# A change to a kernel

A Trainium2 kernel in raw Bass. Each change is traced through the code before it is run; then its result is given, and at the end why.

## The inputs

From the reference program:

~~~python
D_MODEL = 1024
BATCH = 1
SEQ = 256
DEPTH = 2
HEAD_DIM = 64
HEADS_PER_GROUP = 4
GROUP_WIDTH = HEADS_PER_GROUP * HEAD_DIM
N_MIXERS = 4
D_MIX = N_MIXERS * GROUP_WIDTH
MLA_Q_RANK = 192
MLA_KV_RANK = 128
MLA_NOPE_DIM = HEAD_DIM
MLA_ROPE_DIM = 32
MLA_V_DIM = HEAD_DIM
ROPE_THETA = 10000.0
Q_BLOCK = 128
MOBA_BLOCK = 256
MOBA_TOPK = 3
MOBA_Q_CHUNK = 32
CONV_WIDTH = 31
NUM_BUCKETS = 32
MAX_DISTANCE = 1024
NORM_EPS = 1e-6
COLS_MLA = MLA_Q_RANK + MLA_KV_RANK + MLA_ROPE_DIM
COLS_SB = 3 * GROUP_WIDTH
COLS_MOBA = 3 * GROUP_WIDTH
COLS_CONV = 2 * GROUP_WIDTH
COLS_GATE = D_MIX
D_IN_PROJ = COLS_MLA + COLS_SB + COLS_MOBA + COLS_CONV + COLS_GATE
SPLITS = [COLS_MLA, COLS_MLA + COLS_SB, COLS_MLA + COLS_SB + COLS_MOBA,
          COLS_MLA + COLS_SB + COLS_MOBA + COLS_CONV]
CHUNK = 64
N_MIXERS_2 = 2
GLA_HEADS = 4
GLA_DK = D_MODEL // 2
GLA_DV = D_MODEL
GLA_DK_HEAD = GLA_DK // GLA_HEADS
GLA_DV_HEAD = GLA_DV // GLA_HEADS
GLA_GATE_RANK = 16
MAX_REL = 128
def setup_inputs(seed=0):
    out = dict(first_inputs(seed))
    for name, value in second_inputs(seed + 1).items():
        if name != "x":
            out[name + "_2"] = value
    return out
def setup_inputs(seed=0):
    import zlib
    import numpy as np
    out = dict(_drawn_inputs(seed))
    spreads = {}
    factors = {'mla_q_norm_g': 5.222,
     'mla_kv_norm_g': 2.984,
     'conv_ln_b': 3.386,
     'gla_b_gk_2': 7.111,
     'gla_g_norm_2': 23.59,
     'att_b_in_2': 7.52,
     'att_rel_bias_2': 5.903}
    for name, (base, spread) in spreads.items():
        noise = np.random.default_rng([zlib.crc32(name.encode()), seed]).standard_normal(out[name].shape)
        drawn = base * np.exp(spread * noise) if base else spread * noise
        out[name] = __import__('jax').numpy.asarray(drawn.astype(out[name].dtype))
    for name, factor in factors.items():
        out[name] = (out[name] * factor).astype(out[name].dtype)
    return out
~~~

## The kernel

This version passes the check below. Parts that the changes do not touch are left out, as marked.

~~~python
from contextlib import ExitStack
import math
import concourse.bass as bass
from concourse import mybir
import numpy as np
F32 = mybir.dt.float32
U32 = mybir.dt.uint32
I32 = mybir.dt.int32
ALU = mybir.AluOpType
ACT = mybir.ActivationFunctionType
P = 128
S = 256
NT = S // P
D = 1024
KC = D // P
DEPTH = 2
EPS = 1e-6
ROOT_GUESS = 0x5F3759DF
H = 4
HD = 64
QR, KVR, RD = 192, 128, 32
MLA_IN = QR + KVR + RD
QD = HD + RD
# ... lines 24 to 28 left out
NEG = -3.0e38
UNIT = 2048
SLOTS = 6
W1 = 18
A1 = 12
U1 = W1 + A1
T1 = U1 // SLOTS
ORDER = "wwwawwawwawawawa" "wawawawa" "wwawwa"
W_AT = [n for n, c in enumerate(ORDER) if c == "w"]
A_AT = [n for n, c in enumerate(ORDER) if c == "a"]
assert (len(W_AT), len(A_AT)) == (W1, A1)
(U_MLA0, U_MLA1, U_CA, U_CG, U_BQ, U_BK, U_V0, U_V1, U_CQ, U_CK, U_G0, U_G1, U_G2, U_G3,
 U_O0, U_O1, U_O2, U_O3) = W_AT
U_GATE = (U_G0, U_G1, U_G2, U_G3)
C_PRE, C_QG, C_KVG, C_DWW, C_DWB, C_LNG, C_LNB, C_PWB = 0, 8, 10, 11, 73, 75, 77, 79
NCOL = 81
M_UQ, M_UKV, M_PW = 0, 768, 1280
NSMALL = 1792
# ... lines 47 to 56 left out
B_ADA, B_LNG, B_LNB, B_GN, B_QK = 0, 64, 88, 112, 120
# ... lines 58 to 60 left out
NG = 16 + AG
N_GLA = DEPTH * U1
# ... lines 63 to 65 left out
SEVEN = GROUPS - 1
GW_AT = [w + w // 2 for w in range(12)] + [NG - 4 + w for w in range(4)]
GA_AT = [3 * a + 2 for a in range(6)] + [18 + a for a in range(AG - 6)]
ADA_1 = [N_GLA + n for n in GA_AT] + [N_FF0 + 3 + 3 * g for g in range(SEVEN - 1)] + [N_FF0 + 2 + 3 * (SEVEN - 1)]
# ... lines 70 to 74 left out
        self.sem, self.per = sem, per
    def at(self, layer, k):
        return layer * self.per + k if self.per else k
class Chain:
    def __init__(self, eng, sem):
        self.eng, self.sem, self.n = eng, sem, 0
    def do(self, ins):
        ins.then_inc(self.sem, 1)
        self.n += 1
    def pass_waits(self):
        self.eng.sem_inc(self.sem, 1)
        self.n += 1
    def sync(self, back=0):
        self.eng.wait_ge(self.sem, self.n - back)
def build(nc, x, units, cols, small, post_g, consts, onehot, rel_bias, ccol, crow_in, colb_in, ada_rows,
          ln_rows, low_in, gk_in, att_line, v_row, out):
    with ExitStack() as ctx:
        def sb(name, shape, dt=F32):
            return ctx.enter_context(nc.sbuf_tensor(name, shape, dt))
        def sem(name):
            return ctx.enter_context(nc.semaphore(name))
        def event(name, per):
            return Event(sem(name), per)
# ... lines 98 to 105 stand in the diff
        ZB = ((G[2], 0, 512), (G[3], 512, 512), (A[0], 1024, 256), (A[1], 1280, 256))
        ZPOS = (0, 2, 1, 3)
        zeros = sb("zeros", [P, 512], mybir.dt.bfloat16)
        raw = sb("raw", [P, SLOTS, UNIT])
        xt = sb("xt", [P, NT, D])
        xs = sb("xs", [P, NT, D])
        hT = sb("hT", [P, KC, S])
        gateT = sb("gateT", [P, KC, S])
        yT = sb("yT", [P, KC, S])
        ada = sb("ada", [P, 2 * D])
        acc = sb("acc", [P, DEPTH, 4 * KC])
# ... lines 117 to 135 left out
        guess = sb("guess", [P, 8], I32)
        nt0 = sb("nt0", [P, 8])
        nt1 = sb("nt1", [P, 8])
        rs = sb("rs", [P, 8])
        probs = sb("probs", [P, 2, 384])
        probsT = sb("probsT", [P, 2, 384])
        mx = sb("mx", [P, 2, 2])
        nm = sb("nm", [P, 2, 2])
        rsum = sb("rsum", [P, 2, 2])
        rinv = sb("rinv", [P, 2, 2])
        bst = sb("bst", [P, NT, 12])
# ... lines 147 to 153 stand in the diff
        wgk = sb("wgk", [17, GLA])
        arena = sb("arena", [P, ARENA])
        def views(offset=0):
            at = [offset]
            def view(*dims):
                n = math.prod(dims)
                assert at[0] + n <= ARENA, "the arena is full"
                v = arena[:, at[0]:at[0] + n]
                at[0] += n
                names = "abcd"[:len(dims)]
                if len(dims) == 1:
                    return v
                return v.rearrange(f"p ({' '.join(names)}) -> p {' '.join(names)}", **dict(zip(names, dims)))
            return view
# ... lines 168 to 170 left out
        gb = view1(D)
# ... lines 172 to 176 left out
        kn = view1(NT, H, QD)
        va = view1(NT, H, HD)
        qT = view1(H, S)
        kT = view1(H, S)
        rt = view1(4, NT, H, 16)
        qkB = view1(2, 2, S)
        qkC = view1(2, 2, S)
        vBC = view1(NT, 2 * GW)
        spl = view1(1536)
        lbeta = view1(1536)
        nl = view1(1536)
        th = view1(2, S)
        xg = view1(2, TAPS - 1 + S)
        cacc = view1(2, S)
# ... lines 191 to 196 stand in the diff
        shsc = view2(4 * KC)
        ucoef = view2(4, 2, KC)
        ytmp = view2(NT, D)
        stay = 3 * D + 2 * D + 4 * KC + 8 * KC + NT * D
        view3 = views(stay)
# ... lines 202 to 226 left out
        used = [sem(f"used{i}") for i in range(SLOTS)]
# ... lines 228 to 231 left out
        layer_in, sm_in, gb_in = event("layer_in", 16), event("sm_in", 16), event("gb_in", 16)
        act_step, dve_step = sem("act_step"), sem("dve_step")
# ... lines 234 to 265 left out
        ptp_ready, pt_ready, pv_ready = (event(n, 8) for n in ("ptp_ready", "pt_ready", "pv_ready"))
        osb_ready = event("osb_ready", 1)
        y_ready = event("y_ready", 5)
        conv_ready = event("conv_ready", 2)
# ... lines 270 to 282 stand in the diff
        us_act, us_dve = event("us_act", 3 * KC // 2), event("us_dve", KC // 2)
        xn_ready, xu_ready = event("xn_ready", 2), event("xu_ready", 1)
# ... lines 285 to 311 left out
        mix_tsum = four(flat(xs))
        MIX_SUMS = [four(flat((ytmp, gateT)[u % 2])) for u in range(7)]
# ... lines 314 to 318 left out
        MIX_OUT += [[gateT[:, 2 * u + c].rearrange("p (t n) -> p t n", t=NT) for c in range(2)] for u in range(2)]
        mix_tmp = [b[:, 0:384].rearrange("p (i n) -> p i n", i=3) for b in (
            ken.rearrange("p t h d -> p (t h d)"), cum.rearrange("p h s -> p (h s)"))]
        msum_ready, mtsum_ready, mix_drained = (sem(n) for n in ("msum_ready", "mtsum_ready", "mix_drained"))
# ... lines 323 to 337 stand in the diff
        def _(sp):
            sp.dma_start(cact[:], ccol).then_inc(ccol_in, 16)
# ... lines 340 to 342 left out
            for s in range(SLOTS):
                sp.dma_start(raw[:, s, :], units[s, :, :]).then_inc(landed[s], 16)
# ... lines 345 to 348 left out
            with sp.Fori(1, N_UNITS // SLOTS) as i:
                for s in range(SLOTS):
                    sp.wait_ge(used[s], i)
                    sp.dma_start(raw[:, s, :], units[i * SLOTS + s, :, :]).then_inc(landed[s], 16)
# ... lines 353 to 357 left out
        def _(pool):
# ... lines 359 to 361 left out
            pool.memset(eps_x[:], EPS).then_inc(eps_ready, 1)
# ... lines 363 to 447 left out
            pool.wait_ge(gate_used.sem, 4)
# ... lines 449 to 454 left out
        def _(act):
            ch = Chain(act, act_step)
            def head_exp(h0, j, scale):
                b = j % 2
                act.wait_ge(nm_ready.sem, h0 + j + 1)
                ch.do(act.activation(probs[:, b, 0:P], probs[:, b, 0:P], ACT.Exp, scale=scale,
                                     bias=nm[:, b, 0:1], accum_out=rsum[:, b, 0:1]))
                act.activation(probs[:, b, P:384], probs[:, b, P:384], ACT.Exp, scale=scale,
                               bias=nm[:, b, 1:2], accum_out=rsum[:, b, 1:2]).then_inc(exp_ready.sem, 1)
            def head_copy(h0, j, banks, again=False):
                b = j % 2
                act.wait_ge(ptp_ready.sem, h0 + j + 1)
                if j >= 2 or again:
                    act.wait_ge(pv_ready.sem, h0 + j - 1)
                act.activation(probsT[:, b, :], banks[b][:, 0:384], ACT.Copy).then_inc(pt_ready.sem, 1)
# ... lines 470 to 473 left out
            def x_square(l, t):
                act.wait_ge(x_new.sem, x_new.at(l, t + 1))
                ch.do(act.activation(nl[:, 0:D], xt[:, t, :], ACT.Square, accum_out=ssx[:, t:t + 1]))
                ch.sync()
# ... lines 478 to 488 stand in the diff
                    for i in range(4):
                        c = 4 * q + i
                        act.activation(hT[:, c, t * P:(t + 1) * P], HB[t][q][:, i * P:(i + 1) * P], ACT.Copy,
                                       scale=pre[:, l, c:c + 1]).then_inc(ht_act.sem, 1)
            def root_of(s, t):
# ... lines 494 to 500 stand in the diff
                        c = 4 * q + i
                        act.activation(hT[:, c, t * P:(t + 1) * P], banks[q][:, i * P:(i + 1) * P], ACT.Identity,
                                       scale=ucoef[:, s, 0, c:c + 1], bias=ucoef[:, s, 1, c:c + 1]).then_inc(us_act.sem, 1)
# ... lines 504 to 506 left out
            act.wait_ge(pre_in, 16 * DEPTH)
            layer_input(0, 0)
            for l in range(DEPTH):
# ... lines 510 to 512 left out
                wait_used(act, T1 * l, U_MLA1)
                for t in range(NT):
                    act.activation(mu[:, t, :], A[t][:, 0:MLA_IN], ACT.Copy).then_inc(mu_ready.sem, 1)
                act.wait_ge(mu_ready.sem, mu_ready.at(l, 2))
                for t in range(NT):
                    ch.do(act.activation(cn[:, t, 0:QR], mu[:, t, 0:QR], ACT.Square, accum_out=ss[:, t:t + 1]))
                    last = act.activation(cn[:, t, QR:], mu[:, t, QR:QR + KVR], ACT.Square,
                                          accum_out=ss[:, 2 + t:3 + t])
# ... lines 521 to 523 left out
                wait_used(act, T1 * l, U_CG)
                act.activation(th[:].rearrange("p c s -> p (c s)"), G[1][:], ACT.Tanh, scale=0.5).then_inc(th_ready.sem, 1)
                if l == 0:
                    act.wait_ge(crow_landed, 16)
                    act.activation(lbeta[:, 0:D], crow[:], ACT.Tanh, scale=0.5).then_inc(crow_tanh, 1)
                wait_used(act, T1 * l, U_BQ)
                act.activation(qkB[:, 0], G[2][:], ACT.Copy, scale=HD_SCALE).then_inc(qk_ready.sem, 1)
# ... lines 531 to 533 left out
                act.activation(cT[0:64, 1, :], A[3][0:64, 0:S], ACT.Copy,
                               scale=col[0:64, C_QG + 1:C_QG + 2]).then_inc(ct_ready.sem, 1)
# ... lines 536 to 707 left out
        def _(dve):
# ... lines 709 to 750 left out
            def ada_unit(l, a):
                n = l * U1 + A_AT[a]
                if a < 4:
                    row_unit(n, l * U1 + A_AT[a - 1], a, ada[:, l * D:(l + 1) * D])
                else:
                    column_unit(n, acc[:, 0, 16 * l + 2 * (a - 4):16 * l + 2 * (a - 4) + 2])
# ... lines 757 to 777 left out
            def rotate(src, cs, sn, shape_h):
                lo, hi = (src[..., 0:16], src[..., 16:32])
                tmp = [rt[:, i, :, 0:shape_h, :] if shape_h > 1 else rt[:, i, :, 0, :] for i in range(4)]
# ... lines 781 to 784 left out
            def head_max(h0, j, banks, bias, scale, again=False):
# ... lines 786 to 790 left out
                ch.do(dve.tensor_tensor_reduce(out=probs[:, b, 0:P], in0=banks[b][:, 0:P], in1=bias[:, P:2 * P],
                                               scale=1.0, scalar=NEG, op0=ALU.add, op1=ALU.max,
                                               accum_out=mx[:, b, 0:1]))
                ch.do(dve.tensor_tensor_reduce(out=probs[:, b, P:384], in0=banks[b][:, P:384], in1=bias,
                                               scale=1.0, scalar=NEG, op0=ALU.add, op1=ALU.max,
                                               accum_out=mx[:, b, 1:2]))
                ch.sync()
                dve.tensor_scalar(nm[:, b, :], mx[:, b, :], -scale, None, ALU.mult).then_inc(nm_ready.sem, 1)
            def head_norm(h0, j):
                b = j % 2
                dve.wait_ge(exp_ready.sem, h0 + j + 1)
                ch.do(dve.reciprocal(rinv[:, b, :], rsum[:, b, :]))
                ch.sync()
# ... lines 804 to 833 stand in the diff
                ch.sync()
                ch.do(dve.tensor_scalar(rst[:, c], err[:, c], 1.5, inv[:, c], ALU.add, ALU.mult))
# ... lines 836 to 852 stand in the diff
                x_scale(0, t)
            dve.wait_ge(pre_in, 16 * DEPTH)
            for l in range(DEPTH):
# ... lines 856 to 870 left out
                dve.tensor_scalar(ms[:, 2:4], ss[:, 2:4], 1.0 / KVR, EPS, ALU.mult, ALU.add).then_inc(ms_ready.sem, 1)
                inv_root(2 * l + 1, 4)
                for t in range(NT):
                    dve.tensor_scalar(cn[:, t, 0:QR], mu[:, t, 0:QR], rs[:, t:t + 1], None, ALU.mult).then_inc(cn_ready.sem, 1)
# ... lines 875 to 877 left out
                tmp = rotate(kr, rope[:, :, 0, :], rope[:, :, 1, :], 1)
                for i, op in enumerate((ALU.subtract, ALU.add)):
                    dve.tensor_tensor(kn[:, :, :, HD + 16 * i:HD + 16 * (i + 1)],
                                      tmp[2 * i].unsqueeze(2).to_broadcast([P, NT, H, 16]),
                                      tmp[2 * i + 1].unsqueeze(2).to_broadcast([P, NT, H, 16]), op).then_inc(rope_ready.sem, 1)
# ... lines 883 to 898 left out
                tmp = rotate(qr, cs, sn, H)
# ... lines 900 to 905 left out
                ada_unit(l, 4)
                dve.wait_ge(spl_ready.sem, spl_ready.at(l, 1))
                for b, c0, w in ZB:
                    c = slice(c0, c0 + w)
                    ch.do(dve.scalar_tensor_tensor(lbeta[:, c], b[:, 0:w], 0.0, spl[:, c], ALU.min, ALU.subtract))
                    ch.do(dve.scalar_tensor_tensor(nl[:, c], b[:, 0:w], 0.0, spl[:, c], ALU.max, ALU.add))
                ch.sync()
                for i in range(3):
                    v = (nl[:, 512 * i:512 * (i + 1)].rearrange("p (h q) -> p h q", h=2)[:, :, 0:P] if i < 2
                         else nl[:, 1024:1536].rearrange("p (h q) -> p h q", h=H))
# ... lines 916 to 921 stand in the diff
                    dve.tensor_tensor(lbeta[:, c], b[:], lbeta[:, c], ALU.add).then_inc(lbs_ready.sem, 1)
                def scores_max(j):
                    head_max(8 * l, j, (A[1], A[2]), causal if j < H else moba_bias[:, j - H, :],
                             MLA_SCALE if j < H else 1.0)
                def gate(g):
                    c = slice(2 * g, 2 * g + 2)
                    x = G[1][:].rearrange("p (c s) -> p c s", c=2)
                    dve.wait_ge(gate_tanh.sem, gate_tanh.at(l, g + 1))
                    if g < 3:
                        dve.scalar_tensor_tensor(gateT[:, c, :], th[:], 1.0, x, ALU.add, ALU.mult).then_inc(silu_ready.sem, 1)
                    else:
                        ch.do(dve.tensor_scalar(th[:], th[:], 0.5, 0.5, ALU.mult, ALU.add))
                        ch.sync()
                        dve.tensor_tensor(gateT[:, c, :], th[:], x, ALU.mult).then_inc(silu_ready.sem, 1)
                def gated(k, b):
                    dve.wait_ge(silu_ready.sem, silu_ready.at(l, k // 2 + 1))
                    dve.scalar_tensor_tensor(yT[:, k:k + 2, :], gateT[:, k:k + 2, :], 0.5,
                                             b[:].rearrange("p (c s) -> p c s", c=2), ALU.mult,
                                             ALU.mult).then_inc(y_ready.sem, 1)
# ... lines 941 to 945 left out
                v0 = spl[:, 0:1024].rearrange("p (h q) -> p h q", h=H)[:, :, 0:P]
                v1 = spl[:, 1024:1536].rearrange("p (h q) -> p h q", h=H)
# ... lines 948 to 950 left out
                for j in range(2 * H):
                    if j % 2 == 0:
                        gate(j // 2)
                        if j == 4:
                            dve.wait_ge(osb_ready.sem, osb_ready.at(l, 1))
                            gated(2, G[3])
# ... lines 957 to 968 stand in the diff
                            ch.do(dve.bn_stats(bst[:, t, 0:6], G[2][:, t * GW:(t + 1) * GW]))
# ... lines 970 to 974 left out
                        dve.tensor_scalar(ms[:, 0:2], bag[:, :, 1], EPS, None, ALU.add).then_inc(ms_ready.sem, 1)
                    if j == 3:
                        inv_root(2 * l + 2, 2)
# ... lines 978 to 999 stand in the diff
                    dve.wait_ge(modr_psum.sem, modr_psum.at(lay, 1 + r // 3))
                    row = gate_row[:, GATE_ROW[lay, g], h * 512:(h + 1) * 512]
                    ins = dve.scalar_tensor_tensor(row, b[:], 1.0, row, ALU.add, ALU.add)
                    if r % 2:
                        ins.then_inc(gate_used.sem, 1)
                    else:
                        ch.do(ins)
            def ada_unit_1(n, idx):
                part, i = idx // 4, idx % 4
                if part in (2, 5):
# ... lines 1010 to 1013 left out
            def stage_tiles(s, b=G[3]):
                dve.wait_ge(tp_ready.sem, tp_ready.at(s, 4))
                for i in range(4):
                    c = 4 + i
                    dve.tensor_scalar(hT[:, c, P:S], b[:, i * P:(i + 1) * P], ucoef[:, s, 0, c:c + 1],
                                      ucoef[:, s, 1, c:c + 1], ALU.mult, ALU.add).then_inc(us_dve.sem, 1)
            def gated(s, t, h, y_wait):
                c = slice(h * 512, (h + 1) * 512)
                y_wait()
                ch.do(dve.tensor_tensor(ytmp[:, t, c], G[2 * h + t][:], gate_row[:, GATE_ROW[s // 2, s % 2], c], ALU.mult))
# ... lines 1024 to 1066 left out
            def last_boundary(y_waits):
                def residual_sum(t):
                    for h in range(2):
# ... lines 1070 to 1072 left out
                        ch.do(dve.tensor_tensor_reduce(out=xt[:, t, c], in0=G[2 * h + t][:], in1=xt[:, t, c], scale=1.0,
                                                       scalar=0.0, op0=ALU.add, op1=ALU.add,
                                                       accum_out=sx[:, 2 * t + h:2 * t + h + 1]))
# ... lines 1076 to 1197 left out
            def half_residual(s, h):
                lay, g = s // 2, s % 2
                c = slice(h * 512, (h + 1) * 512)
                dve.wait_ge(seven_ready.sem, seven_ready.at(lay, 1))
# ... lines 1202 to 1207 left out
            def groups(s, n0, per):
                step, lay = per // 3, s // 2
# ... lines 1210 to 1212 left out
                for g in range(SEVEN - 1):
# ... lines 1214 to 1223 left out
                        x_piece(s - 1, g - 1)
                    if per == 9:
# ... lines 1226 to 1232 stand in the diff
                k = SEVEN % 3
                for c in range(2):
                    dve.wait_ge(relu_ready.sem, relu_ready.at(lay, 2 + c))
                    dve.tensor_tensor(hid[:, k, c], relu[:, c], relu[:, c], ALU.mult).then_inc(hid_ready.sem, 1)
                    half_residual(s, c)
            def mixer_weights(u):
                n = N_GLA + GW_AT[2 + u]
                w = raw[:, n % SLOTS, :].rearrange("p (k n) -> p k n", k=KC)
# ... lines 1241 to 1250 left out
                dve.tensor_tensor(d[:, 3], a[0][1], d[:, 1], ALU.subtract).then_inc(msum_ready, 1)
# ... lines 1252 to 1424 left out
        def _(pe):
# ... lines 1426 to 1433 left out
            def unit_n(turns, n, act_t, banks, half, width=512):
                s = n % SLOTS
                wait_landed(pe, turns, n)
                for t in range(NT):
                    for k in range(4):
                        mm = pe.matmul(banks[t][:, 0:width], act_t[:, 4 * half + k, t * P:(t + 1) * P],
                                       raw[:, s, k * 512:k * 512 + width],
                                       start=(half == 0 and k == 0), stop=(half == 1 and k == 3))
                mm.then_inc(used[s], 1)
# ... lines 1443 to 1455 left out
            def values(h0, j, b, v0, v1):
# ... lines 1457 to 1459 left out
                pe.wait_ge(pt_ready.sem, h0 + j + 1)
                pe.matmul(o[:, c:c + S], v0, probsT[:, j % 2, 0:S], start=True, stop=False)
                pe.matmul(o[:, c + P:c + S], v1, probsT[:, j % 2, S:384], start=False, stop=True).then_inc(pv_ready.sem, 1)
# ... lines 1463 to 1472 left out
            def first_units(l, t):
                for half, u in enumerate((U_MLA0, U_MLA1)):
                    wait_landed(pe, T1 * l, u)
                    for k in range(4):
                        if t == 1 and half == 1:
                            pe.wait_ge(ht_dve.sem, ht_dve.at(l, k + 1))
                        else:
                            pe.wait_ge(ht_act.sem, ht_act.at(l, 8 * t + 4 * half + k + 1))
                        mm = pe.matmul(A[t][:, 0:MLA_IN], hT[:, 4 * half + k, t * P:(t + 1) * P],
                                       raw[:, u % SLOTS, k * 512:k * 512 + MLA_IN],
# ... lines 1483 to 1500 stand in the diff
            for l in range(DEPTH):
                for t in range(NT):
# ... lines 1503 to 1508 left out
                unit_t(T1 * l, U_CA, hT, G[0])
                unit_t(T1 * l, U_CG, hT, G[1])
# ... lines 1511 to 1586 left out
                for j in range(2 * H):
# ... lines 1588 to 1596 left out
                    if j == H + 1:
                        pe.wait_ge(y_ready.sem, y_ready.at(l, 1))
# ... lines 1599 to 1607 left out
                    if j == 2:
                        pe.wait_ge(at_ready.sem, at_ready.at(l, 2))
                        for h in range(H):
# ... lines 1611 to 1615 left out
                            mm = pe.matmul(o[:, c + P:c + S], vBC[:, 1, h * HD:(h + 1) * HD],
                                           spl[:, 1024 + z * P:1024 + (z + 1) * P], start=False, stop=True)
# ... lines 1618 to 1623 left out
                                                  cnat[:, t, c * P:(c + 1) * P], ident)
                        mm.then_inc(cvp_ready.sem, 1)
# ... lines 1626 to 1632 stand in the diff
                    for c in range(2):
# ... lines 1634 to 1642 stand in the diff
                    mm = pe.matmul(b[:], ones, ada[:, c:c + 512], start=True, stop=True)
                    if b is A[3] or b is A[0]:
# ... lines 1645 to 1659 left out
            def unit_tile(s, n, b, t, after=0):
# ... lines 1661 to 1669 left out
                if t == NT - 1:
                    mm.then_inc(used[n % SLOTS], 1)
# ... lines 1672 to 1690 left out
            def up_products(s, n, g, part):
                lay = s // 2
# ... lines 1693 to 1762 left out
            def mixer_unit(u, free=None):
# ... lines 1764 to 1772 left out
                if free is not None:
                    pe.wait_ge(mix_drained, free)
# ... lines 1775 to 1782 left out
                product(6, lambda k: a[:, 3, k], lambda k: hT[:, 4 + k, P:S]).then_inc(used[n % SLOTS], 1)
            for t in range(NT):
                pe.wait_ge(x_new.sem, x_new.at(DEPTH, t + 1))
                transposes(0, t, xt, UB[t])
                for w in range(2):
                    unit_tile(0, N_GLA + GW_AT[w], G[w], t, 3 + 4 * w if t == 0 else 0)
                if t == 0:
                    modulation(0)
            pe.wait_ge(gla_in, 32)
            for k in range(KC):
                wait_tile(0, 1, k)
                mm = pe.matmul(A[1][0:16, 0:S], wlow[:, k, :], hT[:, k, :], start=(k == 0), stop=(k == KC - 1))
            mm.then_inc(lowp_ready, 1)
            pe.wait_ge(low_ready, 1)
            pe.wait_ge(gate_used.sem, 2)
# ... lines 1798 to 2019 left out
def n_unit(w, c0, half, width=512):
# ... lines 2021 to 2023 left out
def ada_unit(w, a):
    return w[2 * (a % 4) * P:(2 * (a % 4) + 2) * P, (a // 4) * D:(a // 4 + 1) * D].reshape(2, P, D).transpose(1, 0, 2).reshape(P, UNIT)
# ... lines 2026 to 2070 left out
    part = [None] * NG
    for n, u in zip(GW_AT + GA_AT, ws + ada1[:AG]):
        part[n] = u
# ... lines 2074 to 2095 left out
    colb = np.concatenate([columns(b_ada[:, [0, 1, 3, 4]].reshape(-1)), columns(ln_g[:3].reshape(-1)),
                           columns(ln_b[:3].reshape(-1)), columns(i["gla_g_norm_2"][0].reshape(-1)),
                           columns(qk.reshape(-1))], 1)
# ... lines 2099 to 2119 left out
~~~

## The check

Each version is built for the chip and then run in the instruction-level simulator with its race detector on. The run must end, and the outputs must be finite and agree with the reference within bounds. A version can fail by a data race, a semaphore race, a deadlock, NaN or inf, wrong values, a read of memory that it has not written, or a refusal by the build. The simulator fills memory that was never written with NaN and refuses most reads of bytes that still belong to an earlier tile.

## Change 1, to the kernel above

~~~diff
--- before.py
+++ after.py
@@ -98,8 +98,6 @@
         psum = ctx.enter_context(nc.psum_tensor("bank", [P, 8 * 512], F32))
         bank = [psum[:, 512 * i:512 * (i + 1)] for i in range(8)]
         G, A = bank[:4], bank[4:]
-        OY = (psum[:, 0:1024], psum[:, 5 * 512:7 * 512])
-        OB = ((G[0], A[1]), (G[1], A[2]))
         HB = ((G[2], G[3]), (G[0], G[1]))
         UB = ((G[0], G[1]), (A[1], A[2]))
         ROWB = ((G[2], G[3], A[3], A[0]), (A[1], A[2], A[3], A[0]))
@@ -147,7 +145,7 @@
         bag = sb("bag", [P, NT, 2])
         eps, eps_x = sb("eps", [P, 1]), sb("eps_x", [P, 1])
         pre = sb("pre", [P, DEPTH, KC])
-        ssx, ssy = sb("ssx", [P, NT]), sb("ssy", [P, NT])
+        ssx, ssy, ybias, yneg = sb("ssx", [P, NT]), sb("ssy", [P, 2 * NT]), sb("ybias", [P, NT]), sb("yneg", [P, NT])
         root, neg, inv, err, rst = (sb(n, [P, NT]) for n in ("root", "neg", "inv", "err", "rst"))
         colb = sb("colb", [P, NCOLB])
         wlow = sb("wlow", [P, KC, 16])
@@ -191,6 +189,18 @@
         zline = view1(H, S)
         cnat = zline[:, 0:2, :]
         zT = zline[:, 2:4, :]
+        flat3 = lambda b: b[:].rearrange("p a b -> p (a b)")
+        flat4 = lambda b: b[:].rearrange("p a b c -> p (a b c)")
+        at = views()
+        at(NCOL + NSMALL + D + H * S)
+        mu_cn, ct_qn = at(NT * MLA_IN + NT * (QR + KVR)), at(3 * S + NT * H * QD)
+        OUT_W = [[lbeta[:, 0:D], nl[:, 0:D], flat3(qT), flat3(kT)],
+                 [flat4(qkB), flat4(qkC), mu_cn[:, 0:D], ct_qn[:, 0:D]]]
+        OUT_D = [[b.rearrange("p (k n) -> p k n", k=2) for b in (
+            [spl[:, S * i:S * (i + 1)] for i in range(4)],
+            [spl[:, D:D + S], spl[:, D + S:D + 2 * S]] + [rt[:].rearrange("p a b c d -> p (a b c d)")[:, S * i:S * (i + 1)]
+                                                          for i in range(2)])[half]] for half in range(2)]
+        OUT_S = [ct_qn[:, D:D + 512], flat4(kn)[:, 0:512], flat3(th), flat4(va)]
         view2 = views()
         gate_row = view2(3, D)
         ln_row = view2(2, D)
@@ -270,13 +280,13 @@
         cvp_ready = event("cvp_ready", 3)
         cnat_ready = event("cnat_ready", 2)
         z_conv = event("z_conv", 2)
-        o_ready, osq_ready, sso_ready = event("o_ready", 1), event("osq_ready", 2), event("sso_ready", 2)
+        osq_ready, sso_ready = event("osq_ready", 4), event("sso_ready", 2)
         zeros_ready, low_ones, att_zero = sem("zeros_ready"), sem("low_ones"), sem("att_zero")
         colb_ready, gla_in, row_in, lnrow_in, line2_in = (sem(n) for n in (
             "colb_ready", "gla_in", "row_in", "lnrow_in", "line2_in"))
         tb_ready = sem("tb_ready")
         modr_psum = event("modr_psum", 2)
-        modc_used, coef_ready, gate_used = event("modc_used", 1), event("coef_ready", 1), event("gate_used", 2)
+        modc_used, coef_ready, gate_used = event("modc_used", 2), event("coef_ready", 2), event("gate_used", 2)
         tp_ready = event("tp_ready", 4)
         y_part, eps_ready = sem("y_part"), sem("eps_ready")
         var_ready, root_ready = event("var_ready", NT), event("root_ready", NT)
@@ -323,15 +333,14 @@
         w_gated, sum_ready, dev_ready = (sem(n) for n in ("w_gated", "sum_ready", "dev_ready"))
         sx, nmean = sb("sx", [P, 2 * NT]), sb("nmean", [P, NT])
         dump = tsum.rearrange("p i k n -> p (i k n)")[:, 0:D]
+        ow_ready, oi_ready, op_ready, ob_ready = (event(*e) for e in (
+            ("ow_ready", 8), ("oi_ready", 2), ("op_ready", 7), ("ob_ready", 4)))
+        OUT_BLOCKS = ((0, 0), (0, 1), (1, 1), (1, 0))
+        out_block = [gateT[:].rearrange("p a b -> p (a b)")[:, 512 * i:512 * (i + 1)] for i in range(4)]
         def wait_landed(eng, turns, n):
             eng.wait_ge(landed[n % SLOTS], 16 * (turns + n // SLOTS + 1))
         def wait_used(eng, turns, n):
             eng.wait_ge(used[n % SLOTS], turns + n // SLOTS + 1)
-        def wait_output(eng, l, t):
-            if t == 0:
-                eng.wait_ge(o_ready.sem, o_ready.at(l, 1))
-            else:
-                wait_used(eng, T1 * l, U_O3)
         N_UNITS = units.shape[0]
         block = ctx.enter_context(nc.Block())
         @block.sync
@@ -478,11 +487,16 @@
                 act.activation(root[:, t:t + 1], ssx[:, t:t + 1], ACT.Sqrt, scale=1.0 / D,
                                bias=eps_x[:]).then_inc(ss_ready.sem, 1)
             def y_square(l, t):
-                wait_output(act, l, t)
-                act.activation(nl[:, 0:D], OY[t], ACT.Square, accum_out=ssy[:, t:t + 1]).then_inc(osq_ready.sem, 1)
-                act.wait_ge(osq_ready.sem, osq_ready.at(l, t + 1))
-                act.activation(root[:, t:t + 1], ssy[:, t:t + 1], ACT.Sqrt, scale=1.0 / D,
-                               bias=eps_x[:]).then_inc(sso_ready.sem, 1)
+                for i in range(2):
+                    k = 2 * t + i
+                    act.wait_ge(ob_ready.sem, ob_ready.at(l, k + 1))
+                    act.activation(nl[:, 0:512], out_block[k], ACT.Square, accum_out=ssy[:, k:k + 1]).then_inc(osq_ready.sem, 1)
+                    act.wait_ge(osq_ready.sem, osq_ready.at(l, k + 1))
+                    if i == 0:
+                        ch.do(act.activation(ybias[:, t:t + 1], ssy[:, k:k + 1], ACT.Identity, scale=1.0 / D, bias=eps_x[:]))
+                ch.sync()
+                act.activation(root[:, t:t + 1], ssy[:, k:k + 1], ACT.Sqrt, scale=1.0 / D,
+                               bias=ybias[:, t:t + 1]).then_inc(sso_ready.sem, 1)
             def layer_input(l, t):
                 for q in range(2 - t):
                     act.wait_ge(htp_ready.sem, htp_ready.at(l, 2 * t + q + 1))
@@ -494,7 +508,7 @@
                 act.wait_ge(var_ready.sem, var_ready.at(s, t + 1))
                 act.activation(root[:, t:t + 1], bag[:, t, 1:2], ACT.Sqrt, bias=eps[:]).then_inc(root_ready.sem, 1)
             def input_tile(s, t, banks):
-                act.wait_ge(coef_ready.sem, coef_ready.at(s // 2, 1))
+                act.wait_ge(coef_ready.sem, coef_ready.at(s // 2, s % 2 + 1))
                 for q in range(2 - t):
                     act.wait_ge(tp_ready.sem, tp_ready.at(s, 2 * t + q + 1))
                     for i in range(4):
@@ -804,30 +818,29 @@
                 ch.do(dve.tensor_scalar(probs[:, b, 0:P], probs[:, b, 0:P], rinv[:, b, 0:1], None, ALU.mult))
                 dve.tensor_scalar(probs[:, b, P:384], probs[:, b, P:384], rinv[:, b, 1:2], None,
                                   ALU.mult).then_inc(pn_ready.sem, 1)
-            def coefficients(lay):
-                wait_used(dve, 0, (U1 + A_AT[A1 - 1], ADA_1[19])[lay])
+            def coefficients(s):
+                lay, i = s // 2, s % 2
+                c = slice(16 * i, 16 * (i + 1))
+                wait_used(dve, 0, (A_AT[A1 - 1], U1 + A_AT[A1 - 1], ADA_1[19], ADA_1[19])[s])
                 dve.wait_ge(colb_ready, 16)
-                dve.tensor_tensor(shsc[:], acc[:, lay], colb[:, B_ADA + 32 * lay:B_ADA + 32 * (lay + 1)],
+                dve.tensor_tensor(shsc[:, c], acc[:, lay, c], colb[:, B_ADA + 32 * lay + 16 * i:B_ADA + 32 * lay + 16 * (i + 1)],
                                   ALU.add).then_inc(modc_used.sem, 1)
-                dve.wait_ge(modc_used.sem, modc_used.at(lay, 1))
-                for i in range(2):
-                    s = 2 * lay + i
-                    sh, sc = shsc[:, 16 * i:16 * i + 8], shsc[:, 16 * i + 8:16 * i + 16]
-                    if s == 0:
-                        ch.do(dve.tensor_scalar(ucoef[:, s, 0, :], sc, 1.0, None, ALU.add))
-                        ch.do(dve.tensor_scalar(ucoef[:, s, 1, :], sh, 1.0, None, ALU.mult))
-                    else:
-                        g, b = (colb[:, c + 8 * (s - 1):c + 8 * s] for c in (B_LNG, B_LNB))
-                        ch.do(dve.scalar_tensor_tensor(ucoef[:, s, 0, :], sc, 1.0, g, ALU.add, ALU.mult))
-                        tmp = (nt0, nt1)[i]
-                        ch.do(dve.scalar_tensor_tensor(tmp[:], sc, 1.0, b, ALU.add, ALU.mult))
-                        ch.sync()
-                        ch.do(dve.tensor_tensor(ucoef[:, s, 1, :], tmp[:], sh, ALU.add))
+                dve.wait_ge(modc_used.sem, modc_used.at(lay, i + 1))
+                sh, sc = shsc[:, 16 * i:16 * i + 8], shsc[:, 16 * i + 8:16 * i + 16]
+                if s == 0:
+                    ch.do(dve.tensor_scalar(ucoef[:, s, 0, :], sc, 1.0, None, ALU.add))
+                    ch.do(dve.tensor_scalar(ucoef[:, s, 1, :], sh, 1.0, None, ALU.mult))
+                else:
+                    g, b = (colb[:, c + 8 * (s - 1):c + 8 * s] for c in (B_LNG, B_LNB))
+                    ch.do(dve.scalar_tensor_tensor(ucoef[:, s, 0, :], sc, 1.0, g, ALU.add, ALU.mult))
+                    tmp = (nt0, nt1)[i]
+                    ch.do(dve.scalar_tensor_tensor(tmp[:], sc, 1.0, b, ALU.add, ALU.mult))
+                    ch.sync()
+                    ch.do(dve.tensor_tensor(ucoef[:, s, 1, :], tmp[:], sh, ALU.add))
                 ch.sync()
                 dve.sem_inc(coef_ready.sem, 1)
-            def root_of(t, ssq):
+            def root_of(t):
                 c = slice(t, t + 1)
-                ch.do(dve.tensor_scalar(neg[:, c], ssq[:, c], -0.5 / D, -0.5 * EPS, ALU.mult, ALU.add))
                 ch.do(dve.reciprocal(inv[:, c], root[:, c]))
                 ch.sync()
                 ch.do(dve.tensor_scalar(err[:, c], inv[:, c], inv[:, c], neg[:, c], ALU.mult, ALU.mult))
@@ -836,17 +849,55 @@
                 ch.sync()
             def x_scale(l, t):
                 dve.wait_ge(ss_ready.sem, ss_ready.at(l, t + 1))
-                root_of(t, ssx)
+                ch.do(dve.tensor_scalar(neg[:, t:t + 1], ssx[:, t:t + 1], -0.5 / D, -0.5 * EPS, ALU.mult, ALU.add))
+                root_of(t)
                 dve.tensor_scalar(xs[:, t, :], xt[:, t, :], rst[:, t:t + 1], None, ALU.mult).then_inc(xs_ready.sem, 1)
+            def y_block(l, k):
+                t, h = OUT_BLOCKS[k]
+                c = slice(512 * h, 512 * (h + 1))
+                dve.wait_ge(ob_ready.sem, ob_ready.at(l, k + 1))
+                dve.wait_ge(gb_in.sem, gb_in.at(l, 16))
+                ch.do(dve.tensor_tensor(xs[:, t, c], out_block[k], gb[:, c], ALU.mult))
             def y_norm(l, t):
-                wait_output(dve, l, t)
-                dve.wait_ge(gb_in.sem, gb_in.at(l, 16))
-                dve.wait_ge(osq_ready.sem, osq_ready.at(l, t + 1))
-                ch.do(dve.tensor_tensor(xs[:, t, :], OY[t], gb[:], ALU.mult))
+                dve.wait_ge(osq_ready.sem, osq_ready.at(l, 2 * t + 1))
+                ch.do(dve.tensor_scalar(yneg[:, t:t + 1], ssy[:, 2 * t:2 * t + 1], -0.5 / D, -0.5 * EPS, ALU.mult, ALU.add))
                 dve.wait_ge(sso_ready.sem, sso_ready.at(l, t + 1))
-                root_of(t, ssy)
+                ch.sync()
+                ch.do(dve.tensor_scalar(neg[:, t:t + 1], ssy[:, 2 * t + 1:2 * t + 2], -0.5 / D, yneg[:, t:t + 1], ALU.mult,
+                                        ALU.add))
+                root_of(t)
                 dve.scalar_tensor_tensor(xt[:, t, :], xs[:, t, :], rst[:, t:t + 1], xt[:, t, :], ALU.mult,
                                          ALU.add).then_inc(x_new.sem, 1)
+            def out_weights(l, half, part):
+                u, w = (U_O0, U_O2)[half], OUT_W[half]
+                b = [[raw[:, (u + h) % SLOTS, k * D:(k + 1) * D] for h in range(2)] for k in range(2)]
+                if part == 0:
+                    ch.do(dve.tensor_tensor(w[0], b[0][1], b[0][0], ALU.subtract))
+                    ch.sync()
+                    ch.do(dve.tensor_tensor(w[1], b[1][1], w[0], ALU.subtract))
+                    ch.sync()
+                    dve.tensor_tensor(w[3], w[1], b[1][0], ALU.subtract).then_inc(ow_ready.sem, 3)
+                else:
+                    dve.tensor_tensor(w[2], b[1][1], b[0][1], ALU.subtract).then_inc(ow_ready.sem, 1)
+            def out_inputs(l, half):
+                d = OUT_D[half]
+                a = [[yT[:, 4 * half + 2 * k:4 * half + 2 * k + 2, t * P:(t + 1) * P] for k in range(2)] for t in range(NT)]
+                ch.do(dve.tensor_tensor(d[0], a[1][0], a[1][1], ALU.add))
+                ch.do(dve.tensor_tensor(d[2], a[0][0], a[1][0], ALU.subtract))
+                ch.sync(1)
+                ch.do(dve.tensor_tensor(d[1], d[0], a[0][0], ALU.subtract))
+                ch.sync()
+                dve.tensor_tensor(d[3], a[0][1], d[1], ALU.subtract).then_inc(oi_ready.sem, 1)
+            def out_sum(l, k, dst, a, b):
+                dve.wait_ge(op_ready.sem, op_ready.at(l, k))
+                if b is None:
+                    ch.do(dve.tensor_copy(dst, a))
+                else:
+                    ch.do(dve.tensor_tensor(dst, a, b, ALU.add))
+                ch.sync()
+            def out_told(l, k, i, a, b, op=ALU.add):
+                dve.wait_ge(op_ready.sem, op_ready.at(l, k))
+                dve.tensor_tensor(out_block[i], a, b, op).then_inc(ob_ready.sem, 1)
             dve.memset(xg[:, :, 0:TAPS - 1], 0.0).then_inc(x_new.sem, 2)
             for t in range(NT):
                 dve.wait_ge(x_in[t], 16)
@@ -916,6 +967,7 @@
                     nh = 2 if i < 2 else H
                     dve.tensor_tensor(v, v, keep.unsqueeze(1).to_broadcast([P, nh, P]), ALU.mult).then_inc(nl_ready.sem, 1)
                 ada_unit(l, 5)
+                ada_unit(l, 6)
                 for i, b in enumerate((G[2], G[3], A[0])):
                     c = slice(512 * i, 512 * (i + 1))
                     dve.wait_ge(sfx_ready.sem, sfx_ready.at(l, i + 1))
@@ -957,12 +1009,20 @@
                         if j == 6:
                             dve.wait_ge(pv_ready.sem, pv_ready.at(l, H))
                             gated(0, G[0])
+                            dve.wait_ge(y_ready.sem, y_ready.at(l, 2))
+                            out_inputs(l, 0)
+                            out_weights(l, 0, 1)
                         if j + 2 < 2 * H:
                             scores_max(j + 2)
                             scores_max(j + 3)
                             head_norm(8 * l, j + 2)
                             head_norm(8 * l, j + 3)
-                        ada_unit(l, 6 + j // 2)
+                        if j < 6:
+                            ada_unit(l, 7 + j // 2)
+                        if j == 4:
+                            for u in (U_O0, U_O1):
+                                wait_landed(dve, T1 * l, u)
+                            out_weights(l, 0, 0)
                     if j == 1:
                         dve.wait_ge(cvp_ready.sem, cvp_ready.at(l, 1))
                         for t in range(NT):
@@ -978,22 +1038,45 @@
                         for t in range(NT):
                             dve.tensor_scalar(cnat[:, t, :], G[2][:, t * GW:(t + 1) * GW], bag[:, t, 0:1],
                                               rs[:, t:t + 1], ALU.subtract, ALU.mult).then_inc(cnat_ready.sem, 1)
+                dve.wait_ge(pv_ready.sem, pv_ready.at(l, 2 * H))
+                gated(4, G[3])
                 dve.wait_ge(silu_ready.sem, silu_ready.at(l, 4))
                 dve.wait_ge(cvp_ready.sem, cvp_ready.at(l, 3))
                 for c in range(2):
                     dve.scalar_tensor_tensor(yT[:, 6 + c, :], G[2][:, c * S:(c + 1) * S],
                                              col[:, C_PWB + c:C_PWB + c + 1], gateT[:, 6 + c, :],
                                              ALU.add, ALU.mult).then_inc(y_ready.sem, 1)
-                dve.wait_ge(pv_ready.sem, pv_ready.at(l, 2 * H))
-                gated(4, G[3])
-                ada_unit(l, 10)
-                ada_unit(l, 11)
+                dve.wait_ge(y_ready.sem, y_ready.at(l, 5))
+                out_inputs(l, 1)
+                for u in (U_O2, U_O3):
+                    wait_landed(dve, T1 * l, u)
+                out_weights(l, 1, 0)
+                out_weights(l, 1, 1)
                 if l == DEPTH - 1:
                     coefficients(0)
-                for t in range(NT):
-                    y_norm(l, t)
-                    if l < DEPTH - 1:
-                        x_scale(l + 1, t)
+                ada_unit(l, 10)
+                s0, s1, s2, s3 = OUT_S
+                out_sum(l, 1, s0, A[3][:], None)
+                out_told(l, 2, 0, s0, G[0][:])
+                y_block(l, 0)
+                out_sum(l, 3, s1, s0, A[0][:])
+                out_sum(l, 4, s3, s1, A[2][:])
+                out_told(l, 5, 1, s3, G[1][:])
+                y_block(l, 1)
+                ada_unit(l, 11)
+                y_norm(l, 0)
+                out_sum(l, 6, s2, s1, G[2][:])
+                out_told(l, 6, 2, s2, A[2][:])
+                y_block(l, 2)
+                if l < DEPTH - 1:
+                    x_scale(l + 1, 0)
+                out_told(l, 7, 3, s2, A[1][:], ALU.subtract)
+                y_block(l, 3)
+                if l == DEPTH - 1:
+                    coefficients(1)
+                y_norm(l, 1)
+                if l < DEPTH - 1:
+                    x_scale(l + 1, 1)
             def gate_rows(lay):
                 dve.wait_ge(row_in, 16 * (lay + 1))
                 for r, (g, h, b) in enumerate(zip((0, 0, 1, 1), (0, 1, 0, 1), ROWB[lay])):
@@ -1226,7 +1309,8 @@
                         ada_unit_1(ADA_1[AG + g], AG + g)
                 if per == 9:
                     ada_unit_1(ADA_1[AG + SEVEN - 1], AG + SEVEN - 1)
-                    coefficients(1)
+                    coefficients(2)
+                    coefficients(3)
                 dve.wait_ge(gate_used.sem, gate_used.at(lay, 2))
                 dve.wait_ge(xu_ready.sem, xu_ready.at(s - 1, 1))
                 seven_sums(n)
@@ -1483,18 +1567,22 @@
                                        start=(half == 0 and k == 0), stop=(half == 1 and k == 3))
                     if t == NT - 1:
                         mm.then_inc(used[u % SLOTS], 1)
-            def last_units(l):
-                for u in (U_O2, U_O3):
-                    wait_landed(pe, T1 * l, u)
-                for t in range(NT):
-                    for i, u in enumerate((U_O2, U_O3)):
-                        for k in range(4):
-                            mm = pe.matmul(OB[i][t][:], yT[:, 4 + k, t * P:(t + 1) * P],
-                                           raw[:, u % SLOTS, k * 512:(k + 1) * 512], start=False, stop=(k == 3))
-                        if t == 1:
-                            mm.then_inc(used[u % SLOTS], 1)
-                        elif i == 1:
-                            mm.then_inc(o_ready.sem, 1)
+            OUT_BANKS = (A[3], G[0], G[1], A[1], A[2], A[0], G[2])
+            def out_product(l, half, j, free=None):
+                u, d, w = (U_O0, U_O2)[half], OUT_D[half], OUT_W[half]
+                a = [[[yT[:, 4 * half + 2 * k + c, t * P:(t + 1) * P] for c in range(2)] for k in range(2)] for t in range(NT)]
+                b = [[[raw[:, (u + h) % SLOTS, (2 * k + c) * 512:(2 * k + c + 1) * 512] for c in range(2)]
+                      for h in range(2)] for k in range(2)]
+                x, y = ((a[0][0], b[0][0]), (a[0][1], b[1][0]), (d[3], b[1][1]), (a[1][1], w[3]), (d[0], w[0]),
+                        (d[1], w[1]), (d[2], w[2]))[j]
+                for c in range(2):
+                    mm = pe.matmul(OUT_BANKS[j][:], x[c] if isinstance(x, list) else x[:, c],
+                                   y[c] if isinstance(y, list) else y[:, 512 * c:512 * (c + 1)],
+                                   start=half == 0 and c == 0, stop=half == 1 and c == 1)
+                    if c == 0 and free is not None:
+                        mm.then_inc(used[free % SLOTS], 1)
+                if half == 1:
+                    mm.then_inc(op_ready.sem, 1)
             pe.wait_ge(zeros_ready, 1)
             zero_work(16)
             pe.wait_ge(ident_in, 16)
@@ -1626,7 +1714,11 @@
                 pe.wait_ge(y_ready.sem, y_ready.at(l, 2))
                 pe.wait_ge(silu_ready.sem, silu_ready.at(l, 4))
                 pe.wait_ge(nm_ready.sem, nm_ready.at(l, 8))
-                unit_n(T1 * l, U_O0, yT, OB[0], 0)
+                pe.wait_ge(pt_ready.sem, pt_ready.at(l, 2 * H))
+                for u in (U_O0, U_O1):
+                    wait_landed(pe, T1 * l, u)
+                out_product(l, 0, 0)
+                out_product(l, 0, 1)
                 head_values(2 * H - 1)
                 pe.wait_ge(z_conv.sem, z_conv.at(l, 2))
                 for e in range(2):
@@ -1634,9 +1726,26 @@
                         mm = pe.matmul(G[2][:, e * S:(e + 1) * S], sm[:, M_PW + c * GW + e * P:M_PW + c * GW + (e + 1) * P],
                                        zT[:, c, :], start=(c == 0), stop=(c == 1))
                 mm.then_inc(cvp_ready.sem, 1)
-                unit_n(T1 * l, U_O1, yT, OB[1], 0)
+                pe.wait_ge(oi_ready.sem, oi_ready.at(l, 1))
+                pe.wait_ge(ow_ready.sem, ow_ready.at(l, 3))
+                out_product(l, 0, 5, U_O0)
+                out_product(l, 0, 4)
+                out_product(l, 0, 2)
                 pe.wait_ge(y_ready.sem, y_ready.at(l, 5))
-                last_units(l)
+                for u in (U_O2, U_O3):
+                    wait_landed(pe, T1 * l, u)
+                pe.wait_ge(ow_ready.sem, ow_ready.at(l, 4))
+                out_product(l, 1, 0, U_O1)
+                out_product(l, 1, 1)
+                pe.wait_ge(oi_ready.sem, oi_ready.at(l, 2))
+                pe.wait_ge(ow_ready.sem, ow_ready.at(l, 8))
+                out_product(l, 1, 5, U_O2)
+                out_product(l, 1, 4)
+                out_product(l, 1, 2)
+                out_product(l, 0, 6, U_O3)
+                out_product(l, 1, 6)
+                out_product(l, 0, 3)
+                out_product(l, 1, 3)
             def modulation(lay):
                 wait_used(pe, 0, (U1 + A_AT[3], ADA_1[23])[lay])
                 for b, c in zip(ROWB[lay], (0, 512, D, D + 512)):
~~~

### Trace

1. The hunks, in order.
- Setup: `OY`, `OB`, `o_ready` and `wait_output` go. `ssy` becomes [P,4]; `ybias` and `yneg` are new.
- `OUT_W`, `OUT_D` and `OUT_S` alias arena views, and `out_block` aliases `gateT`.
- Events: `osq_ready` 4, `modc_used` 2, `coef_ready` 2, and new `ow` 8, `oi` 2, `op` 7, `ob` 4.
- ACT: `y_square` by blocks; `input_tile` waits for its own coefficient step.
- DVE: `coefficients(s)`, `root_of`, `y_block`, `y_norm`, the `out_*` helpers, earlier `ada_unit(l, 6)`, a new tail.
- PE: seven products replace four units, in `A[3], G[0], G[1], A[1], A[2], A[0], G[2]`.

2. Algebra. With A[t][k] and B[k][h], `d` is S1=A10+A11, S2=S1-A00, S3=A00-A10, S4=A01-S2. `w` is T1=B01-B00, T2=B11-T1, T3=B11-B01, T4=T2-B10. The products j=0..6 are A00B00, A01B10, S4B11, A11T4, S1T1, S2T2, S3T3. The sums are s0=P1, block 0=P1+P2, s1=P1+P6, s3=s1+P5, block 1=s3+P3, s2=s1+P7, block 2=s2+P5, block 3=s2-P4. These are C00, C01, C11, C10, matching `OUT_BLOCKS = ((0, 0), (0, 1), (1, 1), (1, 0))`. The signs agree.

3. Counts. Half 1 is issued as j=0,1,5,4,2,6,3, giving `op_ready` 1 to 7. DVE waits 1 for A[3], 2 for G[0], 3 for A[0], 4 for A[2], 5 for G[1], 6 for G[2] and 7 for A[1]; each fits. `ow_ready` adds 3+1+3+1=8, and PE waits 3, 4, 8. `ob_ready` gets 4. `y_ready` gets gated(2), gated(0), gated(4) and two conv writes, 5.

4. Can a raw slot reload under a reader? `U_O0`=24 is read by products 0 and 1 and by `out_weights` part 0. It is freed on the first matmul of (0,5), after the wait for `ow_ready` 3. `U_O1`=25 is read by (0,2) and both weight parts, and is freed in (1,0) after the wait for 4. `U_O2` is freed in (1,5) after 8; `U_O3` in (0,6), behind (1,2). The Trainium skill's tensor engine page states that matmuls start and complete in program order, so earlier slot reads are finished.

5. Does DVE wait for a landing that only its own later work permits? At j=4 it waits for units 24 and 25, after a9=23. Unit 25 replaces 19=a7, done at j=0; 24 replaces 18, which PE uses. Units 27 and 28 replace 21=a8 and 22=G3, both earlier. Unit 26 need not be consumed first. The moved a6 is unit 17, replacing 11=a3, and ahead of it in SP order unit 16 needs V1=10; the PE place of V1 is left out.

6. Operand scratch of half 0. `lbeta` and `nl` take T1 and T2 at j=4, after `osb_ready`, which follows the probabilities' use. T4 goes in `kT`, T3 in `qT`, after `scores_max(7)`, behind the MLA scores. `spl[:, 0:1024]` takes `d` at j=6, after `y_ready` 2. In `out_inputs`, `ch.sync(1)` waits for d[0] and the next sync covers d[1] and d[2] before d[3] signals.

7. Half 1. `qkB` and `qkC` are written after `pv_ready` 8. `at` starts at 81+1792+1024+1024=3921; `mu_cn` is 3921 to 5265 and `ct_qn` 5265 to 6801. T3 sits in 3921 to 4945. Does `coefficients(0)` overwrite it? `shsc` starts at 5120 and `ucoef` ends at 5216, beyond 4945. The s0 slice is `ct_qn[:, 1024:1536]`, disjoint from T4 in its first 1024. s1, s2, s3 need 512 of `kn` (768), `th` (512), `va` (512). Arena loads for the second part, such as `ln_row` at 3072 to 5120, have their waits left out.

8. PSUM starts. Before P1 and P2, PE waits `y_ready` 2 (G[0] drained), `silu_ready` 4 (G[1]), `nm_ready` 8 (A[1], A[2]) and `pt_ready` 8 (transposed probabilities). G[2] holds the conv result; (0,6) starts it only after `y_ready` 5. Each half-0 product has one `start=True`, and no other group enters its bank before its half-1 partner. No DVE instruction takes two PSUM inputs.

9. Row statistics. ACT writes `ssy` columns 2t and 2t+1. `ch.sync()` orders `ybias` before the Sqrt, `osq_ready` orders both accumulations, and `ch.sync()` orders `yneg` before its use as a scalar. `neg` is then -0.5(mean+EPS). Its `nl[:, 0:512]` scratch overlaps T2, but `ob_ready` 1 follows `op_ready` 2, behind (0,5).

10. `out_block` in `gateT`: its last old readers are the gated products, covered by the wait for `y_ready` 5. `y_block` reads after `ob_ready`, and `y_norm` syncs before reading `xs`. At l=0, next-layer transposes in G[2] follow `x_scale(l + 1, 0)`, after s2's sync. A[1] is reused only after tile 1's scale, behind block 3.

11. Does `x_scale(l + 1, 0)` stall DVE? It needs ACT's `x_square(l+1, 0)`, while `y_square(l, 1)` needs block 3, told later by DVE. With ACT order y0, x0, y1 this proceeds; with y0, y1, x0 it would be a cycle. The calls are left out, so nothing shown makes the cycle.

12. At l=1, `x_new` for tile 0 comes before the read of G[2] by `out_sum(l, 6, ...)`, and `modulation(0)` writes G[2]. What holds PE? Its unit tiles need `us_act` from `input_tile(0, 0)`. If ACT issues both `y_square` calls first, the second needs `ob_ready` 3, told after s2's sync, and the order closes. That ACT order is left out too.

13. Coefficients. s=0 takes columns 0 to 15, filled last by unit 29 of layer 0; s=1 takes 16 to 31, filled last by unit 59. `coefficients(1)` follows `ada_unit(1, 11)`, so its wait can be met. `modc_used.at(lay, i + 1)` gives 1, 2, 3, 4, matching four increments.

14. Weighing. The printed algebra, counts, slots, aliases and bank starts agree. The riskiest new access is DVE's late read of G[2] beside `modulation(0)`, closed by `act.wait_ge(ob_ready.sem, ...)` in `y_square(1, 1)` if it precedes the input tile. The next risk is the ACT order of step 11. Neither is shown to fail, so the forecast is a pass with some doubt about a race or a cycle.

Verdict before the run: it passes the check (chance of passing: 70 in 100).

### Result

The version failed with a data race.

~~~text
PsumBankConflict: PSUM bank conflict (core 0): PE WRITE(bank) and the earlier DVE READ(bank) both use PSUM bank 2, partitions 0-31, and nothing orders them: the earlier instruction is DVE instruction #587 and engine PE is only synchronized with DVE instructions through #586.
Prior Instruction I-2038 : DVE TensorTensor wait:S[op_ready]>=13 out=[dt.float32@arena_set+18321:[[21104, 128], [1, 512]]] in=[dt.float32@arena_set+6801:[[21104, 128], [1, 512]], dt.float32@bank_set+1024:[[4096, 128], [1, 512]]] op=AluOpType.add  update:S[dve_step]++1
Current Instruction I-5108 :  PE Matmult wait:S[used5]>=7 out=[dt.float32@bank_set+1024:[[4096, 128], [1, 512]]] in=[dt.float32@ada_set:[[2048, 128], [1, 512]], dt.float32@kst_set+832:[[1344, 128], [1, 128]]] start_tensor_calc=True stop_tensor_calc=True tile_size=(128, 128) tile_position=(0, 0) 
~~~

## Trying a fix

Step 12 named this access. DVE #587 is `out_sum(l, 6, s2, s1, G[2][:])` at l=1, waiting 7+6=13; #586 is likely `y_norm(1, 0)`'s `x_new`. PE's wait `used5` >= 7 is `modulation(0)`, unit 41. A repair must complete that read before tile 0's `x_new`.

~~~diff
--- before.py
+++ after.py
@@ -1065,6 +1065,6 @@
                 y_block(l, 1)
                 ada_unit(l, 11)
+                out_sum(l, 6, s2, s1, G[2][:])
                 y_norm(l, 0)
-                out_sum(l, 6, s2, s1, G[2][:])
                 out_told(l, 6, 2, s2, A[2][:])
                 y_block(l, 2)
~~~

`ch.sync()` inside `out_sum` completes the read of G[2] before `y_norm` signals `x_new`, which PE awaits. `G[3]`, `A[3]` and `A[0]` are already drained, and A[1] and A[2] wait for tile 1. Product 6 needs nothing from `y_norm(l, 0)`, so no cycle is added, and no count changes. The main remaining risk is an arena load or a left-out access that this stop hid. Chance of passing: 82 in 100.

The patched version passed the check.

The run confirms that reading `G[2]` before tile 0's `x_new` removes the conflict and makes no cycle; the patched version was not run on a chip. The patch cures the fault. It gives up the overlap of `y_norm(l, 0)` with the wait for `op_ready` 6, also at l=0, where the read already preceded `x_scale(l + 1, 0)`; moving the read only at l == DEPTH - 1 would keep it at l=0. The try said that a repair must put the read before tile 0's `x_new`, which is too strict: a wait on PE ahead of the write of `G[2]` in `modulation(0)`, met only after that read, would order the two as well. The try marks #586 as likely.

## Why change 1 failed

The simulator's message gives the rule, and the Trainium skill's PSUM page agrees: a TensorE write meeting a VectorE read in one bank and quadrant raises an error and can return wrong data. Before the change the late output banks were 0, 1, 5 and 6, and PE's wait for `y_ready` 5 had drained `G[2]`. A chip would be harmed if the two overlap, or if the overwrite comes first (not run).

The trace in hindsight. Step 12 found the exact pair, "`modulation(0)` writes G[2]", and asked what holds PE. It closed the order through `y_square(1, 1)` only on the condition that ACT issues that call before `input_tile(0, 0)`, and it left that condition unproved. Step 14 made this "if" the closing line and still forecast a pass, and that forecast was wrong.

The printed waits gave no such order. `input_tile` waits for `coef_ready`, raised by `coefficients(0)` before the `out_sum` calls, and for `tp_ready`, raised by PE. Step 11 had also shown that, at l=0, y0, y1, x0 would be a cycle: the second `y_square` needs `ob_ready` 4, told after `x_scale(l + 1, 0)`. ACT thus had to serve tile 0's next stage first there, which made the opposite order at l=1 a poor assumption.

Step 10's argument for l=0 holds because `x_scale(l + 1, 0)` follows the `G[2]` read; at l=1 that call is absent. The patched version gives both layers the read first, ahead of `y_norm(l, 0)`.

To carry over. When a change adds a read of a PSUM bank after the increment that releases another engine's next phase, list that phase's reads and writes by bank and find a wait that is met only after the new read. Check the last layer separately where a call that gave the order is skipped.
